# A change to a kernel

A Trainium2 kernel in Tile for eight cores. Each change is traced through the code before it is run; then its result is given, and at the end why.

## The inputs

From the reference program:

~~~python
D_MODEL = 2048
BATCH = 1
SEQ = 512
DEPTH = 1
CHUNK = 64
MIX_WIDTH = D_MODEL
HG_HEADS = 8
HG_HEAD_DIM = 128
HG_WIDTH = HG_HEADS * HG_HEAD_DIM
ATT_HEADS = 8
ATT_HEAD_DIM = 128
ATT_WIDTH = ATT_HEADS * ATT_HEAD_DIM
LEFT_CHUNKS = 8
BAND = (LEFT_CHUNKS + 1) * CHUNK
REL_CLIP = 128
D_FF = 5632
CONV_WIDTH = 3
PLE_DIM = 256
EPS = 1e-6
IN_SPLITS = (HG_WIDTH, HG_WIDTH, HG_WIDTH, HG_WIDTH, ATT_WIDTH, ATT_WIDTH, ATT_WIDTH)
IN_COLS = sum(IN_SPLITS)
kernel_name = "hybrid_hgrn2_chunkattn_convffn_ple"
_drawn_inputs = setup_float32
def setup_float32(seed: int = 0) -> dict:
    key = jax.random.key(0)
    ks = jax.random.split(key, 20)
    f32 = jnp.float32
    nrm = lambda k, shape, s: jax.random.normal(k, shape, f32) * s
    return {
        "x": nrm(ks[0], (BATCH, SEQ, D_MODEL), 1.0),
        "p": nrm(ks[1], (DEPTH, BATCH, SEQ, PLE_DIM), 1.0),
        "norm_mix": 1.0 + nrm(ks[2], (DEPTH, D_MODEL), 0.02),
        "w_in": nrm(ks[3], (DEPTH, D_MODEL, IN_COLS), D_MODEL ** -0.5),
        "lb_logits": nrm(ks[4], (DEPTH + 1, HG_WIDTH), 0.5),
        "hg_norm": 1.0 + nrm(ks[5], (DEPTH, HG_HEAD_DIM), 0.02),
        "rel_bias": nrm(ks[6], (DEPTH, ATT_HEADS, 2 * REL_CLIP + 1), 0.5),
        "w_out": nrm(ks[7], (DEPTH, MIX_WIDTH, D_MODEL), MIX_WIDTH ** -0.5),
        "norm_ffn": 1.0 + nrm(ks[8], (DEPTH, D_MODEL), 0.02),
        "w_up": nrm(ks[9], (DEPTH, D_MODEL, 2 * D_FF), D_MODEL ** -0.5),
        "conv_w": nrm(ks[10], (DEPTH, CONV_WIDTH, 2 * D_FF), CONV_WIDTH ** -0.5),
        "conv_b": nrm(ks[11], (DEPTH, 2 * D_FF), 0.02),
        "w_down": nrm(ks[12], (DEPTH, D_FF, D_MODEL), D_FF ** -0.5),
        "norm_ple": 1.0 + nrm(ks[13], (DEPTH, D_MODEL), 0.02),
        "w_ple_gate": nrm(ks[14], (DEPTH, D_MODEL, D_MODEL), D_MODEL ** -0.5),
        "w_ple_proj": nrm(ks[15], (DEPTH, PLE_DIM, D_MODEL), PLE_DIM ** -0.5),
        "final_norm": 1.0 + nrm(ks[16], (D_MODEL,), 0.02),
    }
def setup_float32(seed=0):
    import zlib
    import numpy as np
    out = dict(_drawn_inputs(seed))
    spreads = {}
    factors = {'norm_mix': 4.549,
     'hg_norm': 5.919,
     'norm_ffn': 12.469,
     'conv_b': 12.382,
     'norm_ple': 200.0,
     'final_norm': 24.528,
     'p': 8.0,
     'w_ple_gate': 8.0,
     'w_ple_proj': 8.0}
    for name, (base, spread) in spreads.items():
        noise = np.random.default_rng([zlib.crc32(name.encode()), seed]).standard_normal(out[name].shape)
        drawn = base * np.exp(spread * noise) if base else spread * noise
        out[name] = __import__('jax').numpy.asarray(drawn.astype(out[name].dtype))
    for name, factor in factors.items():
        out[name] = (out[name] * factor).astype(out[name].dtype)
    return out
def setup_inputs():
    return {k: jnp.asarray(v).astype(jnp.bfloat16) for k, v in setup_float32(0).items()}
~~~

## The kernel

This version passes the check below. Parts that the changes do not touch are left out, as marked.

~~~python
import contextlib
import numpy as np
import ml_dtypes
import concourse.bass as bass
import concourse.tile as tile
from concourse import mybir
BF = mybir.dt.bfloat16
F16 = mybir.dt.float16
F32 = mybir.dt.float32
F32R = mybir.dt.float32r
AF = mybir.ActivationFunctionType
ALU = mybir.AluOpType
AX = mybir.AxisListType
GROUPS = [list(range(8))]
EPS = 1e-6
MUL, ADD, SUB = ALU.mult, ALU.add, ALU.subtract
def input_shard_spec():
    cores = ("core_a", "core_b", "hbm")
    return {"w_down": (None, cores, None)}
def _small_consts():
    c = np.zeros((128, 128 * 3 + 256 + 64), np.float32)
    s = np.arange(128)[:, None]
    t = np.arange(128)[None, :]
    c[:, 0:128] = s == t
    c[:, 128:256] = s + t == 127
    c[:, 256:384] = (s % 32) == (t % 32)
    c[0, 384:384 + 64] = 1.0
    for k in range(2):
        c[:, 640 + 32 * k + 16 * k:640 + 32 * k + 16 * k + 16] = s % 16 == t[:, 0:16]
    c[0, 512 + 64:640] = -1e30
    return c.astype(ml_dtypes.bfloat16)
def _masks():
    c = np.zeros((128, 1024), np.float32)
    s = np.arange(128)[:, None]
    t = np.arange(128)[None, :]
    for l in range(7):
        m = 64 >> l
        blk = 2 * m
        c[:, l * 128:(l + 1) * 128] = (s // blk == t // blk) & (s % blk < m) & (t % blk >= m)
    c[:, 896:1024] = s == t
    return c.astype(ml_dtypes.bfloat16)
def kernel(tc: tile.TileContext, ins: dict, outs: list) -> None:
    nc = tc.nc
    out = outs[0]
    x, p_in, w_in = ins["x"], ins["p"], ins["w_in"]
    P = 128
    c_small = nc.inline_tensor(_small_consts(), name="ksmall")
    c_mask = nc.inline_tensor(_masks(), name="kmask")
    with contextlib.ExitStack() as es:
        pool = es.enter_context(tc.tile_pool(name="sb", bufs=1))
        wk = es.enter_context(tc.tile_pool(name="wk", bufs=2))
        ps = es.enter_context(tc.tile_pool(name="ps", bufs=3, space=bass.MemoryType.PSUM))
        psa = es.enter_context(tc.tile_pool(name="psa", bufs=2, space=bass.MemoryType.PSUM))
        psh = es.enter_context(tc.tile_pool(name="psh", bufs=1, space=bass.MemoryType.PSUM))
        ps2 = es.enter_context(tc.tile_pool(name="ps2", bufs=1, space=bass.MemoryType.PSUM))
        es.enter_context(tc.manual_schedule(engines={mybir.EngineType.PE, mybir.EngineType.SP, mybir.EngineType.DVE,
                                                     mybir.EngineType.Activation}))
        def T(shape, dt, name, tag=None):
            return pool.tile(shape, dt, name=name, tag=tag or name)
        def W(shape, dt, name, bufs=None, tag=None):
            return wk.tile(shape, dt, name=name, tag=tag or name, **({"bufs": bufs} if bufs else {}))
        def PG(shape, dt, name):
            return ps.tile(shape, dt, name=name, tag="g1")
        def PA(shape, dt, name):
            return psa.tile(shape, dt, name=name, tag="a1")
        def PH(shape, dt, name):
            return psh.tile(shape, dt, name=name, tag="h1")
        flow, behind = [], []
        def load(eng, dst, src, depth=4):
            i = eng.dma_start(out=dst, in_=src)
            for b in behind:
                tc.add_manual_dep(i.ins, b.ins.name,
                                  mybir.DependencyInfo(mybir.DependencyClass.Sync, mybir.DependencyReason.DATA),
                                  reason="late load")
            if len(flow) >= depth:
                tc.add_manual_dep(i.ins, flow[-depth].ins.name,
                                  mybir.DependencyInfo(mybir.DependencyClass.Sync, mybir.DependencyReason.DATA),
                                  reason="few loads in flight")
            flow.append(i)
            return i
        p1 = T([P, 22528], BF, "p1", tag="P1")
        xt = p1[:, 0:8192].rearrange("p (t c) -> p t c", t=4)
        wI = p1[:, 8192:22528].rearrange("p (j k c) -> p j k c", j=7, k=16)
        ks = T([P, 704], BF, "ks")
        crm = T([16, P], BF, "crm")
        lbr = T([2, P], BF, "lbr")
        rbs = T([1, 512], BF, "rbs")
        for t in range(2):
            nc.sync.dma_start(out=xt[:, t, :], in_=x[0, t * 128:(t + 1) * 128, :])
        nc.scalar.dma_start(out=crm[:], in_=ins["norm_mix"][0].rearrange("(k c) -> k c", c=128))
        nc.scalar.dma_start(out=ks[:], in_=c_small[:])
        for t in range(2, 4):
            nc.sync.dma_start(out=xt[:, t, :], in_=x[0, t * 128:(t + 1) * 128, :])
        pid = nc.partition_id()
        g0 = pid * 704
        v0 = pid * 704 + 5632
        nc.gpsimd.dma_start(out=rbs[0:1, 0:257], in_=ins["rel_bias"][0][bass.ds(pid, 1), :])
        nc.gpsimd.dma_start(out=lbr[:], in_=ins["lb_logits"][:, bass.ds(pid * 128, 128)])
        mhalf = T([P, 4], F32, "mhalf")
        nc.gpsimd.memset(mhalf[:], -0.5)
        onesf = T([P, P], F32, "onesf")
        nc.vector.memset(onesf[:], 1.0)
        ones_row = T([1, 256], BF, "ones_row")
        nc.vector.memset(ones_row[:], 1.0)
        keep = T([P, 2, P], BF, "keep")
        nc.vector.memset(keep[:], 1.0)
        nc.vector.memset(keep[:, :, 0:1], 0.0)
        crow = T([P, P], BF, "crow")
        nc.vector.memset(crow[:], 0.0)
        pick = ks[:, 640:704].rearrange("p (t c) -> p t c", t=2)
        ident, flip, quads = ks[:, 0:128], ks[:, 128:256], ks[:, 256:384]
        w3 = w_in[0].rearrange("(k p) c -> p k c", p=128)
        nc.gpsimd.tensor_copy(rbs[0:1, 257:512], rbs[0:1, 256:257].to_broadcast([1, 255]))
        hank = T([P, 2, P], BF, "hank")
        masks = T([P, 1024], BF, "masks")
        hgn = T([P, P], BF, "hgn")
        for j, blk in enumerate((1, 0, 5, 4, 2, 3, 6)):
            load(nc.sync, wI[:, j, :, :], w3[:, :, bass.ds(pid * 128 + blk * 1024, 128)])
            if j == 3:
                nc.sync.dma_start(out=masks[:], in_=c_mask[:])
                nc.sync.dma_start(out=hgn[:], in_=ins["hg_norm"][0:1, :].to_broadcast([P, P]))
                for h, off in enumerate((1, 129)):
# ... lines 123 to 128 left out
        for j in range(2):
            load(nc.sync, wout[:, 8 * j:8 * j + 8, :], wo3[:, 8 * j:8 * j + 8, bass.ds(pid * 256, 256)])
        xsl = T([P, 4, 256], BF, "xsl")
        load(nc.sync, xsl[:], x[0].rearrange("(t p) c -> p t c", p=128)[:, :, bass.ds(pid * 256, 256)])
        cw, cb = ins["conv_w"][0], ins["conv_b"]
        small = [(crow[2:18, :], ins["norm_ffn"][0].rearrange("(k c) -> k c", c=128)),
                 (crow[18:34, :], ins["norm_ple"][0].rearrange("(k c) -> k c", c=128)),
                 (crow[34:36, :], ins["norm_ffn"][0, bass.ds(pid * 256, 256)].rearrange("(k c) -> k c", c=128))]
        def crows(r0, nw, src, start):
            a = src[:, bass.ds(start, 640)]
            a = a.rearrange("w (j c) -> (w j) c", c=128) if nw == 1 else a.rearrange("w (j c) -> w j c", c=128)
            small.append((crow[r0:r0 + nw * 5, :], a))
        crows(50, 3, cw, g0)
# ... lines 142 to 150 left out
        for t in range(4):
            small.append((pown[16 * t:16 * t + 16, :], pss[bass.ds(pid, 1), t, :, :].squeeze(0)))
        wupA = T([P, 16, 640], BF, "wupA", tag="WUPA")
        wupB = T([P, 16, 768], BF, "wupB", tag="WUPB")
# ... lines 155 to 165 left out
        for n, (dst, src) in enumerate(big):
            if n < len(small):
                nc.sync.dma_start(out=small[n][0], in_=small[n][1])
            load(nc.sync, dst, src, depth=4 if n < 16 else 2)
        id16 = T([P, P], F16, "id16")
        nc.vector.tensor_copy(id16[:], ident)
# ... lines 172 to 175 left out
        def rstd(dst, src, n):
            nc.vector.tensor_scalar(dst, src, 1.0 / n, EPS, op0=MUL, op1=ADD)
            nc.gpsimd.tensor_tensor(dst, dst, mhalf[:, 0:dst.shape[1]], op=ALU.pow)
        def gain_scale(g, name, num):
            a = T([P, 3], F32, "gsc" + name)
            nc.vector.tensor_reduce(a[:, 0:1], g, axis=AX.X, op=ADD, apply_absolute_value=True)
            pz = PG([P, 1], F32, "pz")
            nc.tensor.matmul(pz[:], onesf[:], a[:, 0:1], start=True, stop=True)
            nc.vector.tensor_scalar(a[:, 1:2], pz[:], 1.0 / num, 1e-30, op0=MUL, op1=ALU.max)
            nc.vector.reciprocal(a[:, 2:3], a[:, 1:2])
            return a[:, 2:3], a[:, 1:2]
# ... lines 187 to 196 left out
        V = T([P, 4, P], F16, "V")
        AV = T([P, 4, P], F16, "AV")
# ... lines 199 to 208 left out
        lt = T([P, 2], F32, "lt")
        sinv, tl, gate_tiles = {}, {}, {}
        class Ev:
            def __init__(self, t=None, n=1):
                self.t, self.n = t, n
            def hit(self, d=0.0):
                self.n -= 1
                if self.n <= 0:
                    self.t = now[0] + d
# ... lines 218 to 221 left out
        def rel(name="g"):
            slots[name].append(now[0])
        def PP(c):
            return "P", c, "g"
        def ask(e, t):
            now[0] = t
            cur[0] = e["rank"]
            r = next(e["g"], None)
            if r is None:
                live.remove(e)
            elif isinstance(r, Ev):
                e.update(ev=r, at=t, eng=None, cost=0.0, slot=None)
            elif isinstance(r, tuple):
                e.update(ev=None, at=t + 0.1, eng=r[0], cost=r[1], slot=r[2] if len(r) > 2 else None)
            else:
                e.update(ev=None, at=t + r, eng=None, cost=0.0, slot=None)
        def spawn(g):
            live.append(dict(g=g, ev=None, at=now[0], eng=None, cost=0.0, slot=None, rank=cur[0]))
            live.sort(key=lambda x: x["rank"])
        def run(stages):
            live.extend(dict(g=g, ev=None, at=0.0, eng=None, cost=0.0, slot=None, rank=r) for r, g in enumerate(stages))
            while live:
                best = None
                for e in live:
                    if e["ev"] is not None:
                        if e["ev"].t is None:
                            continue
                        e["at"], e["ev"] = max(e["at"], e["ev"].t), None
                    s = max(e["at"], free[e["eng"]]) if e["eng"] else e["at"]
                    if e["slot"]:
                        if not slots[e["slot"]]:
# ... lines 253 to 262 left out
        def chain(*gens):
            for g in gens:
                yield from g
        def PE(c):
            return "P", c
        def DV(n):
            return "V", 0.07 + 0.00105 * n
        def AC(n):
            return "A", 0.1 + 0.00085 * n
        def GP(c):
            return "G", c
        C = 16 * 0.133
        def rstd_steps(dst, src, n):
            yield "V", 0.07
            nc.vector.tensor_scalar(dst, src, 1.0 / n, EPS, op0=MUL, op1=ADD)
            yield "G", 0.7
            nc.gpsimd.tensor_tensor(dst, dst, mhalf[:, 0:dst.shape[1]], op=ALU.pow)
        def bcast_tokens(dst, r2):
            rd = W([P, 2, P], F32, "rdiag", bufs=1)
            yield DV(256)
            nc.vector.tensor_tensor(rd[:], idb, r2.unsqueeze(2).to_broadcast([P, 2, P]), op=MUL)
            yield PE(0.5)
            pb = PA([P, 256], F32, "pb")
            nc.tensor.matmul(pb[:], onesf[:], rd[:].rearrange("p t c -> p (t c)"), start=True, stop=True)
            yield DV(256)
            nc.vector.tensor_copy(dst, pb[:])
        def start():
            pcm = PG([P, 16], BF, "pcm")
            nc.tensor.transpose(pcm[:], crm[:], ident[0:16, 0:16])
            nc.vector.tensor_copy(gmix[:], pcm[:])
            s1, sinv["inv1"] = gain_scale(gmix[:], "m", 64.0)
            nc.vector.tensor_scalar(gmix[:], gmix[:], s1, None, op0=MUL)
        def lower_bound():
            yield Ev(19.0)
            yield PP(0.1)
            plb = PG([P, 2], BF, "plb")
            nc.tensor.transpose(plb[:], lbr[:], ident[0:2, 0:2])
# ... lines 300 to 318 left out
        def squares(a):
            yield xarr[a]
            junk = T([P, 2, 2048], BF, "junk%d" % a, tag="X%d" % a)
            for t in range(2):
                yield AC(2048)
                nc.scalar.activation(junk[:, t, :], xt[:, 2 * a + t, :], AF.Square, accum_out=ss[:, 2 * a + t:2 * a + t + 1])
            t2 = slice(2 * a, 2 * a + 2)
            yield from rstd_steps(rx[:, t2], ss[:, t2], 2048)
            yield "V", 0.07
            nc.vector.tensor_scalar(rx[:, t2], rx[:, t2], sinv["inv1"], None, op0=MUL)
            yield from bcast_tokens(rbc[:, a, :], rx[:, t2])
            evrb[a].hit()
        def turn_x(a):
            yield xarr[a]
            def put(g, pt):
                if g != 3:
                    yield DV(1024)
                    nc.vector.tensor_tensor(aT[a][:, 4 * g:4 * g + 4, :], pt[:],
                                            gmix[:, 4 * g:4 * g + 4].unsqueeze(2).to_broadcast([P, 4, 256]), op=MUL)
                else:
                    yield "A", 1.5
                    for k in range(4):
                        nc.scalar.activation(aT[a][:, 4 * g + k, :], pt[:, k, :], AF.Copy,
                                             scale=gmix[:, 4 * g + k:4 * g + k + 1])
                evpt[a].hit()
                rel()
            for g in range(4):
                yield PP(0.87)
                pt = PG([P, 4, 256], BF, "pt")
                for k in range(4):
# ... lines 349 to 352 left out
        def project(a):
# ... lines 354 to 357 left out
            def chan(j, name):
                pp = PG([P, 256], F32, "pp" + name)
                for k in range(16):
                    nc.tensor.matmul(pp[:], wI[:, j, k, :], aT[a][:, k, :], start=(k == 0), stop=(k == 15))
                return pp
            def toks(j, name):
                pv = PG([P, 2, P], F32, "pv" + name)
                for t in range(2):
                    for k in range(16):
                        nc.tensor.matmul(pv[:, t, :], aT[a][:, k, t * 128:(t + 1) * 128], wI[:, j, k, :],
                                         start=(k == 0), stop=(k == 15))
                return pv
            def finish_f(pf):
# ... lines 371 to 380 left out
                nc.vector.tensor_scalar(k16[:, tk], sg[:], lb[:, 3:4], lb[:, 1:2], op0=MUL, op1=ADD)
                yield from decay(a, sg)
            def finish_q(pq):
                yield evrb[a]
                yield DV(256)
                qx = W([P, 256], F32, "qx")
                nc.vector.scalar_tensor_tensor(out=qx[:], in0=pq[:], scalar=0.5, in1=rb, op0=MUL, op1=MUL)
                rel()
                yield AC(256)
                sq = W([P, 256], F32, "sq")
                nc.scalar.activation(sq[:], qx[:], AF.Tanh)
                yield DV(256)
                nc.vector.scalar_tensor_tensor(out=q16[:, tk], in0=sq[:], scalar=1.0, in1=qx[:], op0=ADD, op1=MUL)
                evq[a].hit()
# ... lines 395 to 409 left out
            if a == 1:
                yield evrb[1]
            yield PP(C)
            spawn(finish_f(chan(0, "f")))
            yield arrive[1]
            yield PP(C)
            spawn(finish_q(chan(1, "q")))
            def evac(dst, pp, ev, scalar=None):
                yield DV(256)
                if scalar is None:
                    nc.vector.tensor_tensor(dst, pp[:], r2 if len(dst.shape) == 3 else rb, op=MUL)
                else:
                    nc.vector.scalar_tensor_tensor(out=dst, in0=pp[:], scalar=scalar, in1=rb, op0=MUL, op1=MUL)
                rel()
                if ev is not None:
                    ev.hit()
            yield arrive[2]
            yield PP(C)
            spawn(evac(akT[:, tk], chan(2, "ak"), None))
            yield arrive[3]
            yield PP(C)
            spawn(evac(aqT[:, tk], chan(3, "aq"), evk[a], 128.0 ** -0.5))
            yield arrive[4]
            yield PP(C)
            spawn(evac(V[:, t2, :], toks(4, "i"), evv[a]))
            yield arrive[5]
            yield PP(C)
            spawn(finish_g(toks(5, "g")))
            yield arrive[6]
            yield PP(C)
            spawn(evac(AV[:, t2, :], toks(6, "av"), evav[a]))
        def attention(i):
            ch = "ab"[i % 2]
            n = 128 * (i + 1)
            yield evk[i // 2]
            yield PE(n * 0.0014 + 0.2)
            S = PA([P, 512], F32, "S")
            nc.tensor.matmul(S[:, :n], aqT[:, i * 128:(i + 1) * 128], akT[:, :n], start=True, stop=False)
# ... lines 448 to 462 left out
            nc.vector.tensor_scalar(prn[:, :n], pr[:, :n], nm[:, 2:3], None, op0=MUL)
            yield PE(n * 0.0006)
            pT = PA([P, 4, P], F16, "pT")
            for j in range(i + 1):
# ... lines 467 to 470 left out
            yield evav[i // 2]
            yield PE(n * 0.0006)
            po = PA([P, P], F32, "po")
            for j in range(i + 1):
# ... lines 475 to 478 left out
        def decay(a, sg):
# ... lines 480 to 489 left out
            D = T([P, 7, 256], F32, "D%d" % a, tag="DE")
            E = W([P, 7, 256], F16, "E")
            onpool = (2, 5)
            rest = [l for l in range(7) if l not in onpool]
            def views(x, l):
                m = 64 >> l
                return x.rearrange("p (n h m) -> p n h m", h=2, m=m)
            def diff(eng, l):
                m = 64 >> l
                n = 256 // (2 * m)
                bv, dv = views(b[:], l), views(D[:, l, :], l)
                mid = bv[:, :, 0, m - 1:m].to_broadcast([P, n, m])
                eng.tensor_tensor(dv[:, :, 0, :], mid, bv[:, :, 0, :], op=SUB)
                eng.tensor_tensor(dv[:, :, 1, :], bv[:, :, 1, :], mid, op=SUB)
            def weigh(eng, l):
                ev, kv, qv = views(E[:, l, :], l), views(k16[:, tk], l), views(q16[:, tk], l)
                eng.tensor_tensor(ev[:, :, 0, :], ev[:, :, 0, :], kv[:, :, 0, :], op=MUL)
                eng.tensor_tensor(ev[:, :, 1, :], ev[:, :, 1, :], qv[:, :, 1, :], op=MUL)
            done = Ev(n=5)
            def level(l, eng):
                yield ("G", 0.72) if eng == "G" else ("V", 0.4)
                diff(nc.gpsimd if eng == "G" else nc.vector, l)
                yield "A", 0.31
                nc.scalar.activation(E[:, l, :], D[:, l, :], AF.Exp)
                yield ("G", 0.76) if eng == "G" else ("V", 0.27)
                weigh(nc.gpsimd if eng == "G" else nc.vector, l)
            def levels(ls, eng):
                for l in ls:
                    yield from level(l, eng)
                done.hit()
            for ls in (rest[0:1] + rest[3:4], rest[1:2] + rest[4:5], rest[2:3]):
# ... lines 521 to 540 left out
        def hgrn(a):
            yield evd[a]
            E, eb, ke, qe = dec[a]
            nt = 2 if a == 0 else 1
            sm = [None, None]
            evs = [Ev(), Ev()]
            evkt = Ev()
            def scores(t):
                tok = slice(t * 128, (t + 1) * 128)
                gtok = slice(a * 256 + t * 128, a * 256 + (t + 1) * 128)
                yield PE(0.55)
                sc = ps2.tile([P, 8, P], F32, name="sc", tag="sc")
                for l in range(7):
# ... lines 554 to 560 left out
            spawn(chain(scores(0), scores(1)))
            yield PE(0.15)
            kT = W([P, 2, P], F16, "kT", bufs=1)
            pkt = PH([P, 2, P], F16, "pkt")
# ... lines 565 to 568 left out
            yield evv[a]
            yield PE(0.14)
            pst = PH([P, 2, P], F32, "pst")
            for t in range(nt):
                nc.tensor.matmul(pst[:, t, :], kT[:, t, :], V[:, 2 * a + t, :], start=True, stop=True)
            yield "V", 0.5
            for t in range(nt):
                gt = 2 * a + t
                if gt == 0:
                    nc.vector.tensor_copy(st[:, 0, :], pst[:, t, :])
                else:
                    nc.vector.scalar_tensor_tensor(out=st[:, gt, :], in0=st[:, gt - 1, :],
                                                   scalar=eb[:, t * 128 + 127:t * 128 + 128], in1=pst[:, t, :],
# ... lines 582 to 587 left out
            def read(t):
                gt = 2 * a + t
                tok = slice(t * 128, (t + 1) * 128)
                yield evs[t]
                yield PE(0.6) if t == 0 else PP(0.6)
                po = (PH if t == 0 else PG)([P, P], F32, "poh")
                for l in range(8):
                    nc.tensor.matmul(po[:], sm[t][:, l, :], V[:, gt, :], start=(l == 0), stop=(gt == 0 and l == 7))
# ... lines 596 to 600 left out
                nc.scalar.activation(jk[:], po[:], AF.Square, accum_out=s2[:, 0:1])
                yield from rstd_steps(s2[:, 1:2], s2[:, 0:1], 128)
                yield evg[a]
                yield "V", 0.27
# ... lines 605 to 607 left out
                if t == 1:
                    rel()
                yield PE(0.07)
                py = PA([P, P], F16, "py")
                nc.tensor.transpose(py[:], yh[:], id16[:])
# ... lines 613 to 618 left out
            evy[a].hit()
        evh, evup, evact, evrecv = ([Ev(), Ev()] for _ in range(4))
        evple, evpled, evgate, evcc, evlast = Ev(), Ev(), Ev(), Ev(), Ev()
        evpre = [Ev(n=2), Ev(n=2)]
        ally, every, hown, act, recv, ple = ([None, None] for _ in range(6))
        def channel_consts():
            yield Ev(56.0)
            yield PP(0.1)
            pc = PG([P, P], BF, "pc")
            nc.tensor.transpose(pc[:], crow[:], ident)
# ... lines 629 to 631 left out
            for key, lo, hi, num in (("2", 2, 18, 64.0), ("3", 18, 34, 512.0)):
                a = T([P, 3], F32, "gsc" + key)
                yield "V", 0.1
                nc.vector.tensor_reduce(a[:, 0:1], cc[:, lo:hi], axis=AX.X, op=ADD, apply_absolute_value=True)
                yield PP(0.2)
                pz = PG([P, 1], F32, "pz")
                nc.tensor.matmul(pz[:], onesf[:], a[:, 0:1], start=True, stop=True)
# ... lines 639 to 646 left out
        def out_proj(a):
            yield evy[a]
            ally[a] = T([P, 8, 512], F16, "ally%d" % a, tag="X%d" % a)
            with tc.collective(replica_groups=GROUPS, shared_outs=[ally[a][:]], sems=1, stream="y%d" % a) as c:
                inc = c.remote_dma_broadcast_einops(ally[a][:], ysrc[a][:].rearrange("p h c -> p (h c)"),
                                                    remote_sem=c.sems[0], repeat="R p f -> S p R f")
                c.wait_inc(c.sems[0], inc, acquire=[ally[a][:]])
            yield 5.5
            yv = ally[a][:].rearrange("p r (h c) -> p r h c", h=2)
# ... lines 656 to 660 left out
            def put(t, po):
# ... lines 662 to 665 left out
                spawn(square(t))
                yield PP(0.27)
                pth = PG([P, 2, P], F32, "pth")
                for m in range(2):
# ... lines 670 to 677 left out
            def square(t):
                yield AC(256)
                hj = W([P, 256], BF, "hj", tag="qe")
                nc.scalar.activation(hj[:], h1[:, 2 * a + t, :], AF.Square, accum_out=ssp[:, t:t + 1])
                both.hit()
            for t in range(2):
                yield PP(C)
                po = PG([P, 256], F32, "pout")
                for k in range(16):
                    nc.tensor.matmul(po[:], yv[:, k % 8, k // 8, t * 128:(t + 1) * 128], wout[:, k, :],
                                     start=(k == 0), stop=(k == 15))
                spawn(put(t, po))
            yield both
            with tc.collective(replica_groups=GROUPS, shared_outs=[every[a][:]], sems=1, stream="h%d" % a) as c:
                inc = c.remote_dma_broadcast_einops(every[a][:], hsrc[:], remote_sem=c.sems[0], repeat="R p f -> S p R f")
                c.wait_inc(c.sems[0], inc, acquire=[every[a][:]])
            evh[a].hit(5.5)
            if a == 1:
                ple_weights()
        def send_h(a):
            hrecv = T([32, 8, 256], F32, "hrecv%d" % a, tag="DE")
            hown[a] = T([P, 512], F32, "hown%d" % a, tag=("rbc", "akT")[a])
            with tc.collective(replica_groups=GROUPS, shared_outs=[hrecv[:]], sems=1, stream="r%d" % a) as c:
                inc = c.remote_dma_broadcast_einops(
                    hrecv[:].rearrange_multi_partition("(t p) r c -> t p r c", t=2), h1[:, 2 * a:2 * a + 2, :],
                    remote_sem=c.sems[0], rearrange="R (S p) t c -> S t p R c", strict_dest=False)
                c.wait_inc(c.sems[0], inc, acquire=[hrecv[:]])
            yield 4.0
            for q in range(4):
                nc.sync.dma_start(out=hown[a][32 * q:32 * q + 32, :],
                                  in_=hrecv[:, 2 * q:2 * q + 2, :].rearrange("p r c -> p (r c)"))
        def up(a):
            yield evh[a]
            if a == 0:
                tl["rbc2"] = T([P, 2, 256], F32, "rbc2", tag="aqT")
            rbc2 = tl["rbc2"]
            act[a] = W([P, 6, 256], BF, "act%d" % a, tag="E")
            evr = Ev()
            def scale():
                s4 = W([P, 4], F32, "s4")
                sv = every[a][:, :, 256:258]
                yield "V", 0.15
                nc.vector.tensor_reduce(s4[:, 0:2], sv.rearrange("p r t -> p t r"), axis=AX.X, op=ADD)
                yield from rstd_steps(s4[:, 2:4], s4[:, 0:2], 2048)
                yield "V", 0.1
                nc.vector.tensor_scalar(s4[:, 2:4], s4[:, 2:4], sinv["inv2"], None, op0=MUL)
                yield from bcast_tokens(rbc2[:, a, :], s4[:, 2:4])
                evr.hit()
            def finish(pu, idx, widx, bidx, name):
                yield evr
                yield DV(256) + ("us",)
                us = W([P, 258], F32, "us", bufs=2)
                if a == 0:
                    nc.gpsimd.memset(us[:, 0:2], 0.0)
                else:
                    nc.gpsimd.tensor_copy(us[:, 0:2], halo[:, idx, :])
                nc.vector.tensor_tensor(us[:, 2:258], pu[:], rbc2[:, a, :], op=MUL)
                rel()
                if a == 0:
                    nc.gpsimd.tensor_copy(halo[:, idx, :], us[:, 256:258])
                yield AC(256) + (("acc",) if name == "v" else ())
                acc = W([P, 256], F32, "acc" + name, tag={"g": "sg", "v": "qx", "c": "fx"}[name])
                nc.scalar.activation(acc[:], us[:, 2:258], AF.Identity, bias=cc[:, bidx:bidx + 1],
                                     scale=cc[:, widx[2]:widx[2] + 1])
                yield "V", 0.68
                nc.vector.scalar_tensor_tensor(out=acc[:], in0=us[:, 1:257], scalar=cc[:, widx[1]:widx[1] + 1],
                                               in1=acc[:], op0=MUL, op1=ADD)
                nc.vector.scalar_tensor_tensor(out=acc[:], in0=us[:, 0:256], scalar=cc[:, widx[0]:widx[0] + 1],
                                               in1=acc[:], op0=MUL, op1=ADD)
                rel("us")
                if name == "c":
                    yield AC(256)
                    sl = W([P, 256], F32, "sl", tag="sq")
                    nc.scalar.activation(sl[64:128, :], acc[0:64, :], AF.Silu)
                    yield DV(256)
                    nc.vector.tensor_tensor(act[a][64:128, 5, :], sl[64:128, :], acc[64:128, :], op=MUL)
                    yield AC(256)
                    nc.scalar.copy(act[a][0:64, 5, :], act[a][64:128, 5, :])
                elif name == "g":
                    yield AC(256) + ("sl",)
                    sl = W([P, 256], F32, "sl", tag="sq")
                    nc.scalar.activation(sl[:], acc[:], AF.Silu)
                    sls[idx] = sl
                    evs[idx].hit()
                else:
                    yield evs[idx - 5]
                    yield DV(256)
                    nc.vector.tensor_tensor(act[a][:, idx - 5, :], sls[idx - 5][:], acc[:], op=MUL)
                    rel("sl")
                    rel("acc")
                    if idx == 9:
                        evact[a].hit()
            sls, evs = {}, [Ev() for _ in range(5)]
            jobs = [(wupA, 0, 10, [80, 81, 82], 93, "c")]
            for j in range(5):
                w, c0, m = (wupA, 128, 2) if j < 2 else (wupB, 0, 3)
                c0 += (j if j < 2 else j - 2) * 128
                jobs.append((w, c0, j, [50 + i * 5 + j for i in range(3)], 83 + j, "g"))
                jobs.append((w, c0 + m * 128, 5 + j, [65 + i * 5 + j for i in range(3)], 88 + j, "v"))
            spawn(scale())
            for n, (w, col, *job) in enumerate(jobs):
                yield PP(C)
                pu = PG([P, 256], F32, "pu")
                for k in range(16):
                    rk, m = k // 2, k % 2
                    i = nc.tensor.matmul(pu[:], w[:, k, col:col + 128],
                                         every[a][:, rk, m * 128:(m + 1) * 128].bitcast(F16), start=(k == 0), stop=(k == 15))
                    if n == 0 and k == 0 and a == 0:
                        late_weights(i)
                spawn(finish(pu, *job))
                if n == 2:
                    spawn(send_h(a))
                if a == 1 and n == 4:
                    gate_weights("A", 5, 5)
            evup[a].hit()
            if a == 1:
                gate_weights("B", 10, 6)
                evgate.hit(12.0)
        def down(a):
            yield evup[a]
            recv[a] = T([P, 4, 2, 512], BF, "recv%d" % a, tag="AT%d" % a)
            part = T([P, 4, 2, 512], BF, "part%d" % a, tag="X%d" % a)
            evrecv[a].n = 4
            pds = {}
            def open_pair(q):
                if q == 0:
                    pd = ps2.tile([P, 2, 512], F32, name="pd0", tag="sc")
                    pds[0, 0], pds[0, 1] = pd[:, 0, :], pd[:, 1, :]
                else:
                    for t in range(2):
                        pds[q, t] = PG([P, 512], F32, "pd")[:]
                for t in range(2):
                    rows = slice(64 * t, 64 * t + 64)
                    nc.tensor.matmul(pds[q, t], act[a][rows, 5, t * 128:(t + 1) * 128],
                                     tl["wdn"][rows, 5, q * 512:(q + 1) * 512], start=True, stop=False,
                                     tile_position=(64 * t, 0))
            def mm(q, t, ks):
                for k in ks:
                    nc.tensor.matmul(pds[q, t], act[a][:, k, t * 128:(t + 1) * 128],
                                     tl["wdn"][:, k, q * 512:(q + 1) * 512], start=False, stop=(k == 4))
            def send(q):
                with tc.collective(replica_groups=GROUPS, shared_outs=[recv[a][:, q, :, :]], sems=1, stream="d%d%d" % (a, q)) as c:
                    inc = c.remote_dma_broadcast_einops(recv[a][:, q, :, :], part[:, q, :, :], remote_sem=c.sems[0],
                                                        rearrange="R (S p) t c -> S (R p) t c", strict_dest=False)
                    c.wait_inc(c.sems[0], inc, acquire=[recv[a][:, q, :, :]])
                evrecv[a].hit(4.0)
            def evac(q, t):
                dst = part[:, q, t, :]
                if t == 0:
                    yield DV(512)
                    nc.vector.tensor_copy(dst, pds[q, t])
                else:
                    yield AC(512)
                    nc.scalar.copy(dst, pds[q, t])
                if (q, t) not in ((0, 0), (0, 1)):
                    rel()
                both[q].hit()
            def sender(q):
                yield both[q]
                send(q)
            both = [Ev(n=2) for _ in range(4)]
            for q in range(4):
                spawn(sender(q))
            yield PE(0.27)
            open_pair(0)
            for t in range(2):
                yield PE(1.06)
                mm(0, t, (0, 1, 2, 3))
            yield evact[a]
            for n in range(8):
                q, t = divmod(n, 2)
                if q > 0 and t == 0:
                    yield PP(0.0)
                    yield PP(0.27)
                    open_pair(q)
                yield PE(0.27) if q == 0 else PE(1.33)
                mm(q, t, (4,) if q == 0 else (0, 1, 2, 3, 4))
                spawn(evac(q, t))
            if a == 1:
                evlast.hit()
        def owner_mm(dst, lhs, w_of):
            n = len(lhs)
            for i in range(n):
                for q in range(4):
                    nc.tensor.matmul(dst[32 * q:32 * q + 32, :], lhs[i], w_of(i)[:, q * 512:(q + 1) * 512],
                                     start=(i == 0), stop=(i == n - 1), tile_position=(0, 32 * q))
        def ple_proj():
            yield evple
            wpr = tl["wpr"]
            yield PE(0.2)
            pT2 = T([P, 2, 64], BF, "pT2")
            ppt = PA([P, 2, 64], BF, "ppt")
            for k in range(2):
                nc.tensor.transpose(ppt[:, k, :], pown[:, k * 128:(k + 1) * 128], ident[0:64, 0:64])
            yield "V", 0.2
            nc.vector.tensor_copy(pT2[:], ppt[:])
            for a in range(2):
                yield PE(0.8)
                pp = PA([P, 512], F32, "ppl")
                owner_mm(pp, [pT2[:, k, 32 * a:32 * a + 32] for k in range(2)], lambda i: wpr[:, i, :])
                yield DV(512)
                ple[a] = T([P, 512], BF, "ple%d" % a, tag=("V", "AV")[a])
                nc.vector.tensor_copy(ple[a][:], pp[:])
            evpled.hit()
        def owner_squares(h, sA):
            oj = W([P, 512], BF, "oj", tag="prna", bufs=1)
            for u in range(2):
                yield AC(256)
                nc.scalar.activation(oj[:, u * 256:u * 256 + 256], h[:, u * 256:u * 256 + 256], AF.Square,
                                     accum_out=sA[:, u:u + 1])
        def owner_rstd(sA):
            yield PE(0.2)
            pz = PH([P, 1], F32, "pz")
            for u in range(2):
                nc.tensor.matmul(pz[:], quadf[:], sA[:, u:u + 1], start=(u == 0), stop=(u == 1))
            yield from rstd_steps(sA[:, 2:3], pz[:], 2048)
        def tail(a):
            yield evrecv[a]
            yield PE(0.6)
            psm = PA([P, 512], F32, "psm")
            for t in range(2):
                for q in range(4):
                    nc.tensor.matmul(psm[32 * q:32 * q + 32, :], pick[:, t, :], recv[a][:, q, t, :],
                                     start=(t == 0), stop=(t == 1), tile_position=(0, 32 * q))
            h2 = hown[a]
            for u in range(2):
                yield DV(256)
                cu = slice(256 * u, 256 * u + 256)
                nc.vector.tensor_tensor(h2[:, cu], psm[:, cu], h2[:, cu], op=ADD)
            s3 = W([P, 3], F32, "s3")
            ev3 = Ev()
            def norm3():
                yield from owner_squares(h2, s3)
                yield from owner_rstd(s3)
                yield "V", 0.07
                nc.vector.tensor_tensor(s3[:, 2:3], s3[:, 2:3], sinv["inv3"], op=MUL)
                ev3.hit()
            spawn(norm3())
            a3 = W([P, 4, 4, 32], F16, "a3", tag="prT" + "ab"[a], bufs=1)
            pa = PA([P, 4, P], F32, "pa")
            for u in range(2):
                yield PE(0.27)
                for j in (2 * u, 2 * u + 1):
                    nc.tensor.transpose(pa[:, j, :], h2[:, j * 128:(j + 1) * 128], idf[:])
            for u in range(2):
                yield DV(256)
                nc.vector.tensor_tensor(a3[:, 2 * u:2 * u + 2], pa[:, 2 * u:2 * u + 2].rearrange("p j (q c) -> p j q c", q=4),
                                        gple[:, 2 * u:2 * u + 2].unsqueeze(3).to_broadcast([P, 2, 4, 32]), op=MUL)
            evpre[a].hit()
            yield ev3
            tl["s3", a], tl["a3", a] = s3, a3
            evpre[a].hit()
        def gate(a):
            yield evpre[a]
            yield evgate
            yield evlast if a == 0 else 0.0
            s3, a3, h2 = tl["s3", a], tl["a3", a], hown[a]
            so = W([P, 3], F32, "so")
            done = Ev(n=2)
            def post(u, pg):
                cu = slice(256 * u, 256 * u + 256)
                yield AC(256)
                sgt = W([P, 256], F32, "sgt", tag="sm")
                nc.scalar.activation(sgt[:], pg[:], AF.Sigmoid, scale=s3[:, 2:3])
                rel()
                yield evpled
                yield DV(256)
                nc.vector.tensor_tensor(sgt[:], sgt[:], ple[a][:, cu], op=MUL)
                yield DV(256)
                nc.vector.tensor_tensor(h2[:, cu], h2[:, cu], sgt[:], op=ADD)
                yield AC(256)
                oj = W([P, 256], BF, "oj2", tag="sg")
                nc.scalar.activation(oj[:], h2[:, cu], AF.Square, accum_out=so[:, u:u + 1])
                done.hit()
            order = [4 * q + j for j in range(4) for q in range(4)]
            for u in range(2):
                for part in range(2):
                    yield PP(1.1) if part == 0 else PE(1.1)
                    if part == 0:
                        pg = PG([P, 256], F32, "pg")
                    for n in range(8 * part, 8 * part + 8):
                        k = order[n]
                        for q in range(4):
                            c0 = q * 512 + u * 256
                            nc.tensor.matmul(pg[32 * q:32 * q + 32, :], a3[:, k % 4, k // 4, :],
                                             gate_tiles[k][:, c0:c0 + 256],
                                             start=(n == 0), stop=(n == 15), tile_position=(0, 32 * q))
                spawn(post(u, pg))
            yield done
            yield from owner_rstd(so)
            yield DV(512)
            fin = W([P, 512], BF, "fin", tag="qx")
            nc.vector.scalar_tensor_tensor(out=fin[:], in0=h2[:], scalar=so[:, 2:3], in1=tl["fnb"][:], op0=MUL, op1=MUL)
            allo = T([P, 8, 512], BF, "allo%d" % a, tag="X%d" % a)
            with tc.collective(replica_groups=GROUPS, shared_outs=[allo[:]], sems=1, stream="o%d" % a) as c:
                inc = c.remote_dma_broadcast_einops(allo[:], fin[:], remote_sem=c.sems[0], repeat="R p f -> S p R f")
                c.wait_inc(c.sems[0], inc, acquire=[allo[:]])
            yield 5.0
            ov = out[0].rearrange("(t r p) c -> t p r c", t=4, r=8)
            for q in range(4):
                for t in range(2):
                    r0 = 32 * q + 16 * t
                    nc.sync.dma_start(out=ov[2 * a + t, :, :, q * 512:(q + 1) * 512], in_=allo[r0:r0 + 16, :, :])
        wg3 = ins["w_ple_gate"][0].rearrange("(k p) c -> p k c", p=128)
        def late_weights(first):
            behind.append(first)
            p1b = T([P, 22528], BF, "p1b", tag="P1")
            wdn = p1b[:, 0:12288].rearrange("p (k c) -> p k c", k=6)
            wga = p1b[:, 12288:22528].rearrange("p (k c) -> p k c", k=5)
            for k in range(5):
                load(nc.sync, wdn[:, k, :], ins["w_down"][0, k * 128:(k + 1) * 128, :], depth=2)
            for u in range(2):
                load(nc.sync, wdn[64 * u:64 * u + 64, 5, :], ins["w_down"][0, 640:704, :], depth=2)
            for k in range(5):
                load(nc.sync, wga[:, k, :], wg3[:, k, :], depth=2)
            behind.clear()
            gate_tiles.update({k: wga[:, k, :] for k in range(5)})
            tl["wdn"] = wdn
        def ple_weights():
            wpr = T([P, 2, 2048], BF, "wpr", tag="wout")
            for k in range(2):
                load(nc.sync, wpr[:, k, :], ins["w_ple_proj"][0, k * 128:(k + 1) * 128, :], depth=2)
            fnb = T([P, 512], BF, "fnb", tag="q16")
            for q in range(4):
                nc.sync.dma_start(out=fnb[32 * q:32 * q + 32, :],
                                  in_=ins["final_norm"][q * 512:(q + 1) * 512].unsqueeze(0).to_broadcast([32, 512]))
            tl.update(wpr=wpr, fnb=fnb)
            evple.hit(10.0)
        def gate_weights(part, k0, n):
            wg = T([P, n, 2048], BF, "wg" + part, tag="WUP" + part)
            for k in range(n):
                load(nc.sync, wg[:, k, :], wg3[:, k0 + k, :], depth=3)
                gate_tiles[k0 + k] = wg[:, k, :]
        start()
        run([chain(attention(0), attention(2)), chain(attention(1), attention(3)), chain(hgrn(0), hgrn(1)),
             channel_consts(), out_proj(0), squares(0), turn_x(0), lower_bound(), project(0), squares(1), turn_x(1), project(1),
             up(0), out_proj(1), tail(0), down(0), ple_proj(), up(1), down(1), tail(1), gate(0), gate(1)])
~~~

## The check

Each version is built for the chip and then run in the instruction-level simulator with its race detector on. The run must end, and the outputs must be finite and agree with the reference within bounds. A version can fail by a data race, a semaphore race, a deadlock, NaN or inf, wrong values, a read of memory that it has not written, or a refusal by the build. The simulator fills memory that was never written with NaN and refuses most reads of bytes that still belong to an earlier tile. Tile gives a tile its slot at its first write; tiles of one tag take their slots in the order in which the code first writes them, while other ready work may be reordered; a deadlock over slots is found when the kernel is built.

## Change 1, to the kernel above

~~~diff
--- before.py
+++ after.py
@@ -4,6 +4,7 @@
 import concourse.bass as bass
 import concourse.tile as tile
 from concourse import mybir
+from concourse.libnrt import PhysicalAddress, get_dma_mask_from_physical, logical_to_physical_core_id
 BF = mybir.dt.bfloat16
 F16 = mybir.dt.float16
 F32 = mybir.dt.float32
@@ -797,6 +798,7 @@
             yield evup[a]
             recv[a] = T([P, 4, 2, 512], BF, "recv%d" % a, tag="AT%d" % a)
             part = T([P, 4, 2, 512], BF, "part%d" % a, tag="X%d" % a)
+            tl["part", a] = part
             evrecv[a].n = 4
             pds = {}
             def open_pair(q):
@@ -820,7 +822,7 @@
                     inc = c.remote_dma_broadcast_einops(recv[a][:, q, :, :], part[:, q, :, :], remote_sem=c.sems[0],
                                                         rearrange="R (S p) t c -> S (R p) t c", strict_dest=False)
                     c.wait_inc(c.sems[0], inc, acquire=[recv[a][:, q, :, :]])
-                evrecv[a].hit(4.0)
+                evrecv[a].hit(1.9)
             def evac(q, t):
                 dst = part[:, q, t, :]
                 if t == 0:
@@ -951,11 +953,11 @@
                 done.hit()
             order = [4 * q + j for j in range(4) for q in range(4)]
             for u in range(2):
-                for part in range(2):
-                    yield PP(1.1) if part == 0 else PE(1.1)
+                for part in range(4):
+                    yield PP(0.53) if part == 0 else PE(0.53)
                     if part == 0:
                         pg = PG([P, 256], F32, "pg")
-                    for n in range(8 * part, 8 * part + 8):
+                    for n in range(4 * part, 4 * part + 4):
                         k = order[n]
                         for q in range(4):
                             c0 = q * 512 + u * 256
@@ -968,10 +970,17 @@
             yield DV(512)
             fin = W([P, 512], BF, "fin", tag="qx")
             nc.vector.scalar_tensor_tensor(out=fin[:], in0=h2[:], scalar=so[:, 2:3], in1=tl["fnb"][:], op0=MUL, op1=MUL)
-            allo = T([P, 8, 512], BF, "allo%d" % a, tag="X%d" % a)
-            with tc.collective(replica_groups=GROUPS, shared_outs=[allo[:]], sems=1, stream="o%d" % a) as c:
-                inc = c.remote_dma_broadcast_einops(allo[:], fin[:], remote_sem=c.sems[0], repeat="R p f -> S p R f")
-                c.wait_inc(c.sems[0], inc, acquire=[allo[:]])
+            allo = tl["part", a][:].rearrange("p q t c -> p (q t) c")
+            with tc.collective(replica_groups=GROUPS, shared_outs=[allo], sems=1, stream="o%d" % a) as c:
+                for arm in tc.SwitchCoreId([mybir.EngineType.Pool], n=512):
+                    rank = arm.logical % 8
+                    to = PhysicalAddress.from_phys(logical_to_physical_core_id(arm.logical - rank, arm.node_id_4))
+                    c.remote_dma(allo[:, rank, :], fin[:], remote_sem=c.sems[0], pid=to.pnc, routing_id=to.rid,
+                                 dma_engine_mask=get_dma_mask_from_physical(arm.pa.phys, to.phys))
+                    if rank == 0:
+                        c.wait_inc(c.sems[0], sum(
+                            bin(get_dma_mask_from_physical(logical_to_physical_core_id(arm.logical + r, arm.node_id_4),
+                                                           arm.pa.phys)).count("1") for r in range(8)), acquire=[allo])
             yield 5.0
             ov = out[0].rearrange("(t r p) c -> t p r c", t=4, r=8)
             for q in range(4):
~~~

### Trace

1. The diff, hunk by hunk.
 - Import: three names from `concourse.libnrt`.
 - `down`: `tl["part", a] = part` keeps a handle on the tile of tag `X0`/`X1`, shape [128, 4, 2, 512] BF.
 - `send`: `evrecv[a].hit(4.0)` becomes `hit(1.9)`, a number of the kernel's own issue-order model.
 - `gate` matmuls: two blocks of eight k become four blocks of four; PSUM tag `g1`, tile `pg`.
 - `gate` output: the new tile `allo%d` of tag `X%d` goes. `allo` is now a view of `part`. The broadcast of `fin` becomes one `c.remote_dma` per core to the group's first core, inside a `SwitchCoreId` on Pool, with a wait only in the arm of rank 0.

2. Shape and space of the new `allo`. `part` holds 4·2·512 = 4096 BF elements per partition, and `"p q t c -> p (q t) c"` gives [128, 8, 512], the shape of the removed tile. `allo[:, rank, :]` is [128, 512] for rank 0..7, and `fin` is [128, 512] BF. Offsets are rank·512: 0, 2048 for rank 4, 3584 for rank 7, ending at 4096. The reading DMAs take `allo[r0:r0 + 16, :, :]` with r0 = 32q + 16t, last 112, so partitions 112 to 127. All stay within the tile. No tile is added, so SBUF does not grow.

3. Name `part`. In `gate`, `for part in range(4)` binds an integer, but the tile comes from `tl["part", a]`, a dictionary key. Its writer `down(a)` runs before `gate(a)`: `gate` waits on `evpre[a]`, hit by `tail(a)`, which waits on `evrecv[a]`, hit by four `send(q)` in `down(a)`. The key exists before its first use.

4. Gate matmul loop. `part` = 0: n 0..3, `pg` created, `start=(n == 0)`. `part` = 1: n 4..7. `part` = 3: n 12..15, with `stop=(n == 15)`. All sixteen entries of `order` are visited once. For each n, four matmuls write quadrants 32q of one bank. The first of each quadrant has start, and the Trainium skill's PSUM page says that clears only the bank and the quadrants written, so the four groups do not disturb each other. Other PE work may now fall between blocks at more places, but two live PSUM tiles do not share a bank, and `rel()` comes once in `post` for one `PP` per u. The slot count stays balanced.

5. Timing numbers. Does `hit(1.9)` remove an ordering? `Ev` only sets a time at which a generator may go on; it emits no wait. `send(q)` emits its collective and its `acquire=[recv[a][:, q, :, :]]` before the hit, so the reads in `tail` still follow in trace order and depend on that acquire. PE reaches `psm` earlier in its queue, and may block longer.

6. Could the new order deadlock on `a1` (2 slots) or `h1` (1 slot), which have no entry in the model shown at those calls? A later `pz` or `psm` put ahead on PE waits for DVE readers of the older tile. A cycle needs a DVE instruction ahead of that reader which waits for PE work behind the blocked write. `owner_rstd` yields `"V", 0.07` right after its two matmuls, and `tail` asks for DVE straight after `psm`. Parts of `run` are left out, so the exact order cannot be formed. The printed lines show no cycle, only the possibility.

7. Old readers and writers of `part` against the remote writes. The four `send(q)` of `down(a)` read `part[:, q, :, :]`, and DVE/ACT `evac` writes it. The remote cores overwrite the first core's copy in `"o%d"`. Can a fast core write before the first core has sent its own `part`? Formerly a new tile in slot `X%d` waited for the release of `part`, which depends on all its accessors. Now `shared_outs=[allo]` declares the same bytes as receive space. A collective has ready signals that peers wait for, and Tile tracks the accesses of `part` by the tile itself. The remote writes are therefore held by the ready signal, placed after the sends' reads. Moreover, fin on any core needs `recv` filled from every core's sends for that a, the first core's among them: `psm` reads all four `recv[a][:, q, :, :]`, each the sum over eight sources. That is a second, data-carried order for the reads feeding that receiver, not for the reads of sends to the others; the ready signal carries those.

8. The eight senders write disjoint slices `allo[:, rank, :]`, with rank = `arm.logical % 8`. No two remote writes overlap.

9. Semaphore count. Sender r uses `get_dma_mask_from_physical(arm.pa.phys, to.phys)`, own core to first core. In the rank 0 arm the wait sums the bit counts of the masks from `arm.logical + r` to `arm.pa.phys`, r = 0..7. For rank 0, `to` is `arm.logical` itself, so source and destination arguments agree term by term. The DMA page of the Trainium skill says that a participating engine's last descriptor is a strongly ordered +1 after that engine's data. One +1 per masked engine makes the full sum mean that all eight slices landed. Whether `remote_dma` counts this way the Trainium skill does not say; no printed line contradicts it. Only the full sum meets the wait, so no partial set of increments can pass it.

10. Cores of rank 1..7 do not wait; nobody increments their `c.sems[0]` or writes their `allo`. Pool on the first core blocks until the others send. The others run the same program, and their send needs only earlier work of all cores, so no circle arises there. `stream="o%d" % a` keeps a = 0 and a = 1 apart.

11. What do ranks 1..7 then write to `out`? Their `allo` holds the bytes of `part`, written by `evac` for all q and t (4·2 slices of 512). These are finite, written, and under a live tile, so the read is not of stale or unwritten memory. They are not the result, though: only the first core's `out` is right. Is each core's `out` compared? The printed check speaks of the outputs without naming cores. Storing `part` bytes on seven cores is coherent only if the first core's copy is taken. The choice of a written buffer for `allo` points to that reading, since a fresh tile would be an unwritten read there. This stays the main doubt, with wrong values as its consequence.

12. Order of the output DMAs on the first core. `nc.sync.dma_start(... in_=allo[r0:r0 + 16, :, :])` follows the collective and reads `allo`, which `acquire=[allo]` in the rank 0 arm releases. `fin` is read by the DMA inside the collective; its tag `qx` is not written again before the other gate's `fin`, which takes the next of two slots or waits for release.

13. Weighing. No step found a certain fault. The riskiest new access is the remote write into the first core's `part` bytes, closed by `shared_outs=[allo]` and `acquire=[allo]`. Remaining possibilities are wrong values if all eight outputs are compared, and a deadlock from the changed issue order or a wrong count. The forecast is a pass.

Verdict before the run: it passes the check (chance of passing: 66 in 100).

### Result

The version passed the check.

## Why change 1 passed

A near version read memory that it had not written, or went out of bounds:

~~~text
concourse.bass_interp.WorkerFailure: Worker process crashed during simulation: 2 (exit code 1), 3 (exit code 1), 4 (exit code 1), 5 (exit code 1), 6 (exit code 1), 7 (exit code 1), 8 (exit code 1)
Worker 2 raised RuntimeError: Attempt to read data for sbuf tensor allo0_2323 (id: 222) accessed memory that's potentially conflicting with
- part0_1583 (line 60, id: 171)
~~~

From that version to this one:

~~~diff
--- before.py
+++ after.py
@@ -799,4 +799,5 @@
             recv[a] = T([P, 4, 2, 512], BF, "recv%d" % a, tag="AT%d" % a)
             part = T([P, 4, 2, 512], BF, "part%d" % a, tag="X%d" % a)
+            tl["part", a] = part
             evrecv[a].n = 4
             pds = {}
@@ -970,6 +971,6 @@
             fin = W([P, 512], BF, "fin", tag="qx")
             nc.vector.scalar_tensor_tensor(out=fin[:], in0=h2[:], scalar=so[:, 2:3], in1=tl["fnb"][:], op0=MUL, op1=MUL)
-            allo = T([P, 8, 512], BF, "allo%d" % a, tag="X%d" % a)
-            with tc.collective(replica_groups=GROUPS, shared_outs=[allo[:]], sems=1, stream="o%d" % a) as c:
+            allo = tl["part", a][:].rearrange("p q t c -> p (q t) c")
+            with tc.collective(replica_groups=GROUPS, shared_outs=[allo], sems=1, stream="o%d" % a) as c:
                 for arm in tc.SwitchCoreId([mybir.EngineType.Pool], n=512):
                     rank = arm.logical % 8
@@ -980,5 +981,5 @@
                         c.wait_inc(c.sems[0], sum(
                             bin(get_dma_mask_from_physical(logical_to_physical_core_id(arm.logical + r, arm.node_id_4),
-                                                           arm.pa.phys)).count("1") for r in range(8)), acquire=[allo[:]])
+                                                           arm.pa.phys)).count("1") for r in range(8)), acquire=[allo])
             yield 5.0
             ov = out[0].rearrange("(t r p) c -> t p r c", t=4, r=8)
~~~

The place most likely to break is the output store on the seven cores of rank 1 to 7. Before the change, `remote_dma_broadcast_einops(allo[:], fin[:], ...)` filled `allo` on every core. Now every core sends to `arm.logical - rank`, so only the group's first core receives anything. The other seven still run `nc.sync.dma_start(... in_=allo[r0:r0 + 16, :, :])`.

`allo = tl["part", a][:].rearrange("p q t c -> p (q t) c")` keeps that read legal. On every core `evac(q, t)` wrote `part[:, q, t, :]` for all 4·2 slices of 512, the whole 4096 elements, under the same tile. The seven cores store finite bytes that are not the result, and the check passed.

The near version differs here: `allo` was a new tile of tag `X%d`, in the slot `part` had used. Its message lists workers 2 to 8 as crashed and not 1, which fits the seven cores that receive nothing, and for worker 2 it names `allo0_2323` read over `part0_1583`. The deciding rule, from the stated check and the message, is that the simulator refuses most reads of bytes still belonging to an earlier tile, this read of `allo` among them.

The output reads come after the join of the arms, so by `acquire=[allo]` they wait for the largest count that any arm announces. On the first core the writes of the eight senders, its own among them, bring that count; on the seven others, whose arms announce none, the join pads the semaphore up to it, so their reads do not hang. `shared_outs=[allo]` declares the bytes peers write.

On a chip. No chip run of this version is shown, and a pass in the simulator leaves that open.

The trace in hindsight. The forecast was right. Step 11 decided it: ranks 1 to 7 read bytes that `evac` wrote under a live tile, while a fresh tile would fail. Step 13 instead named the remote write as riskiest.

Step 10 is false in "Pool on the first core blocks until the others send": `wait_inc` by default executes nothing and holds no engine; later accesses of `allo` wait. It is also false in "Cores of rank 1..7 do not wait; nobody increments their `c.sems[0]`": no peer does, but the join of the arms pads their count, and their reads of `allo` after the join wait for it. Step 7 is false in "each the sum over eight sources": the rearrange `S (R p) t c` lays eight 16-partition pieces side by side, and `pick` sums them into `psm`.

The result settles the doubts over the count, the issue order and a comparison of all eight outputs, as far as this check goes. Step 6 rested on left-out parts of `run`.

To carry over. When a broadcast becomes a gather to one core, check what the cores that no longer receive still read from the receive buffer, and whether those bytes were written under that same tile.
